# A change to a kernel

A Trainium2 kernel in Tile. Each change is traced through the code before it is run; then its result is given, and at the end why.

## The inputs

From the reference program:

~~~python
D_MODEL = 1024
BATCH = 1
SEQ = 256
DEPTH = 2
CHUNK = 64
Q_BLOCK = 128
HEAD_DIM = 64
A_HEADS = 4
B_HEADS = 8
C_HEADS = 8
IDX_HEADS = 4
IDX_DIM = 64
TOPK_MAX = 256
N_BRANCHES = 3
D_FF = 4 * D_MODEL
PLE_DIM = 256
ROPE_THETA = 10000.0
EPS = 1e-6
A_QK = A_HEADS * 2 * HEAD_DIM
A_V = A_HEADS * 2 * HEAD_DIM
A_WIDTH = A_V
B_WIDTH = B_HEADS * HEAD_DIM
C_WIDTH = C_HEADS * HEAD_DIM
IN_SPLITS = (A_QK, A_QK, A_V, B_WIDTH, B_WIDTH, B_WIDTH, C_WIDTH, C_WIDTH, C_WIDTH,
             IDX_HEADS * IDX_DIM, IDX_DIM, IDX_HEADS, N_BRANCHES * D_MODEL)
W_IN_COLS = (2 * A_QK + A_V + 3 * B_WIDTH + 3 * C_WIDTH + IDX_HEADS * IDX_DIM + IDX_DIM
             + IDX_HEADS + N_BRANCHES * D_MODEL)
CTX_LEN = 256
GRID_W = 64
N_MOD = 9
D_FF_2 = 2816
NORM_EPS = 1e-6
RWKV_HEAD = 64
D_RWKV = 3 * D_MODEL // 4
RWKV_HEADS = D_RWKV // RWKV_HEAD
DECAY_RANK = 64
ICLR_RANK = 64
GATE_RANK = 128
DECAY_SCALE = 0.606531
GN_EPS = 64e-5
D_FOURIER = D_MODEL // 4
FOURIER_GROUPS = 4
def setup_inputs(seed=0):
    out = dict(first_inputs(seed))
    for name, value in second_inputs(seed + 1).items():
        if name != "x":
            out[name + "_2"] = value
    return out
def setup_inputs(seed=0):
    import zlib
    import numpy as np
    out = dict(_drawn_inputs(seed))
    spreads = {}
    factors = {'c_q_norm': 8.0,
     'c_k_norm': 7.914,
     'idx_k_norm': 2.846,
     'ple_norm': 6.52,
     'ctx_2': 8.0,
     'c_ctx_2': 8.0,
     'ada_b_2': 4.86,
     'norm_g_2': 5.213,
     'e_w0_2': 3.122,
     'e_w_up_2': 4.432,
     'e_a0_2': 4.4,
     'e_k_k_2': 60.04,
     'e_k_a_2': 3.713,
     'e_gn_w_2': 182.437,
     'e_gn_b_2': 200.0,
     'o_conv_b_2': 64.0,
     'o_cnorm_g_2': 181.827,
     'o_pool_scale_2': 21.963}
    for name, (base, spread) in spreads.items():
        noise = np.random.default_rng([zlib.crc32(name.encode()), seed]).standard_normal(out[name].shape)
        drawn = base * np.exp(spread * noise) if base else spread * noise
        out[name] = __import__('jax').numpy.asarray(drawn.astype(out[name].dtype))
    for name, factor in factors.items():
        out[name] = (out[name] * factor).astype(out[name].dtype)
    return out
~~~

## The kernel

This version passes the check below. Parts that the changes do not touch are left out, as marked.

~~~python
import math
from contextlib import ExitStack
import numpy as np
import concourse.bass as bass
import concourse.tile as tile
from concourse import mybir
F32 = mybir.dt.float32
F32R = mybir.dt.float32r
BF = mybir.dt.bfloat16
I32 = mybir.dt.int32
AF = mybir.ActivationFunctionType
ALU = mybir.AluOpType
AX = mybir.AxisListType
PSUM = bass.MemoryType.PSUM
D = 1024
T = 256
KT = D // 128
EPS = 1e-6
NEG = -1.0e30
TOPK = 64
WCH = 2048
DECAY = 0.606531
GN_EPS = 64e-5
EV, EV_COLS = {}, 0
# ... lines 25 to 27 left out
OV, OV_COLS = {}, 0
for _n, _c in (("cw", 186), ("cb", 6), ("cg", 6), ("ps", 2)):
    OV[_n] = OV_COLS
    OV_COLS += _c
class Act:
    def __init__(s):
        s.hi, s.lo = [], []
class Core:
    NB4, NT2 = 25, 11
    def __init__(s, ctx, tc, a):
        s.ctx, s.tc, s.a, s.nc = ctx, tc, a, tc.nc
        s.uid = 0
        s.bg, s.busy = [], False
        s.cp = ctx.enter_context(tc.tile_pool(name="const", bufs=1))
        s.wp = ctx.enter_context(tc.tile_pool(name="wts", bufs=1))
        s.gp = ctx.enter_context(tc.tile_pool(name="gen", bufs=1))
        s.ps = ctx.enter_context(tc.tile_pool(name="psum", bufs=1, space=PSUM))
        s.consts()
    def mark(s, name):
        pass
    def probe(s, name, ap):
        if "dbg_" + name in s.a:
            s.nc.gpsimd.dma_start(s.a["dbg_" + name], ap)
    def nm(s, base):
        s.uid += 1
        return f"{base}_{s.uid}"
    def tl(s, pool, shape, tag, bufs=1, dt=F32):
        return pool.tile(shape, dt, tag=tag, bufs=bufs, name=s.nm(tag))
    @staticmethod
    def view(t, dims):
        n = int(np.prod(dims))
        t = t[:, :n]
        if len(dims) == 1:
            return t
        names = "abcdef"[:len(dims)]
        return t.rearrange("p (" + " ".join(names) + ") -> p " + " ".join(names), **dict(zip(names, dims)))
    def b4(s, *dims, dt=F32):
        return s.view(s.tl(s.gp, [128, 1024], "b4", s.NB4, dt), dims)
    def ring(s, tag, *dims):
        return s.view(s.tl(s.wp, [128, 1024], tag, {"raw": 4, "whi": 3, "wlo": 3}[tag], F32), dims)
    def t2(s, *dims, dt=F32):
        return s.view(s.tl(s.gp, [128, 576], "t2", s.NT2, dt), dims)
    def small(s, n, tag, bufs=4):
        return s.tl(s.gp, [128, n], tag, bufs)
    def bank(s, tag):
        n = {"acc": 4, "ws": 2, "sm": 2}[tag]
        return s.ps.tile([128, 512], F32, tag=tag, bufs=n, name=s.nm(tag))
    def cload(s, pool, name, shape, eng=None):
        t = pool.tile(shape, F32, tag=name, name="c_" + name)
        (eng or s.nc.gpsimd).dma_start(t, s.a[name])
        return t
    def consts(s):
        nc = s.nc
        s.x = s.cp.tile([128, 2, D], F32, name="x")
        nc.sync.dma_start(s.x, s.a["x"])
        s.ident = s.cload(s.cp, "ident", [128, 128])
        s.identb = s.cp.tile([128, 128], BF, name="identb")
        nc.vector.tensor_copy(s.identb, s.ident)
        s.half = s.cp.tile([128, 16], F32, name="neghalf")
        nc.vector.memset(s.half, -0.5)
        cT = s.cload(s.cp, "cT", [128, KT, 2])
        s.silu_c = s.cp.tile([128, KT, 2], F32, name="silu_c")
        nc.scalar.activation(s.silu_c, cT, AF.Silu)
        s.zb = s.cp.tile([128, 128], BF, name="zero_b")
        nc.vector.memset(s.zb, 0.0)
        s.mod_d = [s.tc.dram_tile([2, 9 * D], F32, name=f"mod_{i}") for i in range(2)]
    def split(s, hi, lo, src):
        s.nc.scalar.copy(hi, src)
        s.nc.vector.tensor_tensor(lo, src, hi.bitcast(F32), op=ALU.subtract)
    def raw(s, src):
        t = s.tl(s.wp, [128, WCH // 2], "raw", 4)
        n = int(np.prod(src.shape[1:]))
        t = t[:, :n]
        dst = t if len(src.shape) == 2 else s.view(t, src.shape[1:])
        s.nc.sync.dma_start(dst, src)
        return t
    def parts(s, src):
        raw = s.raw(src)
        m = raw.shape[1]
        hi = s.tl(s.wp, [128, WCH // 2], "whi", 3, F32R)[:, :m]
        lo = s.tl(s.wp, [128, WCH // 2], "wlo", 3, F32R)[:, :m]
        s.split(hi, lo, raw)
        return hi, lo
    def weights(s, src):
        m = src.shape[1] // 2
        w = [s.parts(src[:, h * m:(h + 1) * m]) for h in range(2)]
        s.tick()
        return w
    def tick(s):
        if s.busy:
            return
        s.busy = True
        for b in s.bg:
            b[2] += b[1]
            while b[2] >= 1:
                b[2] -= 1
                next(b[0], None)
        s.busy = False
    def background(s, gen, rate):
        s.bg.append([gen, rate, 0.0])
    def finish(s, gen, n=None):
        s.busy = True
        while n is None or n > 0:
            if next(gen, s) is s:
                break
            n = n - 1 if n is not None else None
        s.bg = [b for b in s.bg if b[0] is not gen or n is not None]
        s.busy = False
    @staticmethod
    def wk(w, j, nk, n):
        h, r = divmod(j, nk // 2)
        return tuple(t[:, r * n:(r + 1) * n] for t in w[h])
    def mm(s, out, lhsT, rhs, start=True, stop=True):
        s.nc.tensor.matmul(out, lhsT, rhs, start=start, stop=stop, skip_group_check=True)
    def mm3(s, out, ah, al, bh, bl, start, stop):
        s.mm(out, ah, bh, start, False)
        s.mm(out, ah, bl, False, False)
        s.mm(out, al, bh, False, stop)
    def xs(s, outs, X, w, kts, n, first, last):
        for j, kt in enumerate(kts):
            wh, wl = s.wk(w, j, len(kts), n)
            for tt in range(2):
                c = slice(tt * 128, tt * 128 + 128)
                s.mm3(outs[tt], X.hi[kt][:, c], X.lo[kt][:, c], wh, wl, first and j == 0, last and j == len(kts) - 1)
    def ws(s, out, X, w, nk, mb, nmb):
        c = slice(mb * 128, mb * 128 + 128)
        for kt in range(nk):
            wh, wl = s.wk(w, kt, nk, 128 * nmb)
            s.mm3(out, wh[:, c], wl[:, c], X.hi[kt], X.lo[kt], kt == 0, kt == nk - 1)
    def transposes(s, bk, src, n):
        for j in range(n):
            s.nc.tensor.transpose(bk[:, j * 128:(j + 1) * 128], src[:, j * 128:(j + 1) * 128], s.ident)
    def rstd(s, ss, n, width, eps=EPS):
        nc = s.nc
        v = s.small(16, "st_v")
        r = s.small(16, "st_r")
        nc.vector.tensor_scalar(v[:, :n], ss, 1.0 / width, eps, op0=ALU.mult, op1=ALU.add)
        nc.gpsimd.tensor_tensor(r[:, :n], v[:, :n], s.half[:, :n], op=ALU.pow)
        return r[:, :n]
    def norm_T(s, x, gain, shift=None, tag="acc"):
        nc = s.nc
        A = Act()
        H = [s.b4(4, T, dt=F32R) for h in range(2)]
        L = [s.b4(4, T, dt=F32R) for h in range(2)]
        A.hi = [H[k // 4][:, k % 4] for k in range(KT)]
        A.lo = [L[k // 4][:, k % 4] for k in range(KT)]
        for tt in range(2):
            xs = s.b4(D)
            ss = s.small(1, "nrm_ss")
            nc.scalar.activation(xs, x[tt], AF.Square, accum_out=ss)
            r = s.rstd(ss, 1, D)
            nc.vector.scalar_tensor_tensor(xs, x[tt], r, gain, op0=ALU.mult, op1=ALU.mult)
            if shift is not None:
                nc.vector.tensor_tensor(xs, xs, shift, op=ALU.add)
            for h in range(2):
                pt = s.bank(tag)
                s.transposes(pt, xs[:, 512 * h:], 4)
                c = slice(tt * 128, tt * 128 + 128)
                s.split(H[h][:, :, c], L[h][:, :, c], pt.rearrange("p (j t) -> p j t", t=128))
        return A
    @staticmethod
    def bcast(src, n):
        return bass.AP(tensor=src.tensor, offset=src.offset, ap=[[0, 128], [1, n]])
    def row(s, src, n=D):
        t = s.b4(n) if n > 576 else s.t2(n)
        s.nc.gpsimd.dma_start(t, s.bcast(src, n))
        return t
    def mod(s, i, r, m):
        return s.row(s.mod_d[i][r:r + 1, m * D:(m + 1) * D])
    def ada_steps(s):
        nc, a = s.nc, s.a
        for i in range(2):
            for g in range(5):
                nq = 4 if g < 4 else 2
                R = s.t2(512)
# ... lines 203 to 230 left out
    def ctx_steps(s):
# ... lines 232 to 234 left out
        for tt in range(2):
            nc.gpsimd.dma_start(xc[tt], a["ctx"][:, tt])
        X = s.norm_T(xc, s.mod(0, 1, 1), s.mod(0, 1, 0), "sm")
        gate = s.mod(0, 1, 2)
        yield
        for k0, k1 in ((0, 4), (4, 8), (8, 12), (12, 16), (16, 20), (20, 22)):
            F = Act()
# ... lines 242 to 262 left out
        X = s.norm_T(xc, s.mod(0, 1, 4), s.mod(0, 1, 3), "sm")
        yield
        s.zc = {}
        for _ in s.even_z(s.zc, X, False):
            yield
    def swiglu(s, src, X, hi, lo):
        nc = s.nc
        w = s.weights(src)
        bk = s.bank("ws").rearrange("p (j t) -> p j t", t=T)
        for b in range(2):
            s.ws(bk[:, b], X, w, KT, b, 2)
        u = s.t2(2, T)
        nc.scalar.activation(u[:, 0], bk[:, 0], AF.Silu)
        nc.vector.tensor_tensor(u[:, 1], u[:, 0], bk[:, 1], op=ALU.mult)
        s.split(hi, lo, u[:, 1])
    def gated(s, x, c, acc, gate):
        nc = s.nc
        for tt in range(2):
            t = s.t2(512)
            nc.vector.tensor_tensor(t, acc[tt], gate[:, c], op=ALU.mult)
            nc.gpsimd.tensor_tensor(x[tt][:, c], x[tt][:, c], t, op=ALU.add)
    def down(s, acc, fh, fl, w, first, last):
        for k in range(2):
            wh, wl = w[k]
            for tt in range(2):
                c = slice(tt * 128, tt * 128 + 128)
                for h in range(2):
                    o = slice(512 * h, 512 * h + 512)
                    s.mm3(acc[tt][h], fh[:, k, c], fl[:, k, c], wh[:, o], wl[:, o], first and k == 0, last and k == 1)
    def rope_setup(s, pool):
        nc, a = s.nc, s.a
        pi = pool.tile([128, 2], I32, name="pos_i")
        nc.gpsimd.dma_start(pi, a["positions"])
        pf = pool.tile([128, 2], F32, name="pos_f")
        nc.vector.tensor_copy(pf, pi)
        inv = pool.tile([128, 32], F32, name="inv")
        nc.gpsimd.dma_start(inv, a["inv_freq"])
        ang = pool.tile([128, 2, 32], F32, name="ang")
        for tt in range(2):
# ... lines 302 to 307 left out
        k = pool.tile([128, 2, 32], F32, name="turns")
# ... lines 309 to 314 left out
        s.cs = pool.tile([128, 2, 64], F32, name="rope_c")
        s.sn = pool.tile([128, 2, 64], F32, name="rope_s")
# ... lines 317 to 322 left out
    def rope_layer(s, i):
        nc = s.nc
        g = s.b4(5, 2, 64)
        nc.gpsimd.dma_start(g.rearrange("p b c d -> p (b c d)"), s.bcast(s.a["rope_gain"][i], 640))
        for tt in range(2):
            nc.vector.tensor_tensor(s.ropeA[:, :, tt], g[:, :, 0], s.cs[:, tt].unsqueeze(1).to_broadcast([128, 5, 64]), op=ALU.mult)
            nc.vector.tensor_tensor(s.ropeB[:, :, tt], g[:, :, 1], s.sn[:, tt].unsqueeze(1).to_broadcast([128, 5, 64]), op=ALU.mult)
    def rotate(s, src, nh, A, B, out, normed):
        nc = s.nc
        sq = s.t2(nh, 64)
# ... lines 333 to 344 left out
        nc.vector.tensor_tensor(sq, sq, A.unsqueeze(1).to_broadcast([128, nh, 64]), op=ALU.mult)
        nc.vector.tensor_tensor(out, sq, m, op=ALU.add)
    def head_T(s, tmv, n, out, tt):
        pt = s.bank("sm")
        s.transposes(pt, tmv, n)
        s.nc.scalar.copy(out[:, :, tt * 128:tt * 128 + 128], pt[:, :n * 128].rearrange("p (j t) -> p j t", t=128))
    def proj(s, src, X, n=512):
        acc = [s.bank("acc"), s.bank("acc")]
        for c in range(2):
            s.xs([t[:, :n] for t in acc], X, s.weights(src[c]), range(4 * c, 4 * c + 4), n, c == 0, c == 1)
        return acc
    def score_quad(s, q, k, mask, n, qt, sums):
        nc = s.nc
        K = 128 * (qt + 1)
# ... lines 359 to 366 left out
        for e in range(2):
# ... lines 368 to 370 left out
            E = s.t2(2, 256)
# ... lines 372 to 376 left out
    def prob_T(s, E, qt):
        nk = qt + 1
        pt = s.bank("sm")
        for j in range(2):
            s.transposes(pt[:, j * nk * 128:], E[:, j], nk)
        ET = s.t2(4, 128)
        n = 2 * nk
        s.nc.scalar.copy(ET[:, :n], pt[:, :n * 128].rearrange("p (j t) -> p j t", t=128))
        return ET
    def y_T(s, y, yT, qt):
        pt = s.bank("sm")
        s.transposes(pt, y, 4)
        c = slice(qt * 128, qt * 128 + 128)
        s.split(yT[0][:, :, c], yT[1][:, :, c], pt.rearrange("p (j t) -> p j t", t=128))
    def new_yT(s):
        return s.b4(4, T, dt=F32R), s.b4(4, T, dt=F32R)
    @staticmethod
    def as_act(yT):
        A = Act()
        A.hi, A.lo = ([t[:, j] for j in range(4)] for t in yT)
        return A
    def attn_a(s, q, k, v, lam, sub_g):
        nc = s.nc
        yT = s.new_yT()
        for qt in range(2):
            nk = qt + 1
            K = 128 * nk
            sums = s.small(8, "sums")
            rc = s.small(8, "sums")
            O = s.bank("acc")
            for n in (0, 4):
# ... lines 408 to 413 left out
                AT = s.prob_T(E0, qt)
# ... lines 415 to 429 left out
    def attn_c(s, q, k, v, masks):
        nc = s.nc
        yT = s.new_yT()
        for qt in range(2):
# ... lines 434 to 436 left out
            O = s.bank("acc")
            for n in (0, 4):
                Es = s.score_quad(q, k, masks[qt], n, qt, sums)
                for e in range(2):
                    ET = s.prob_T(Es[e], qt)
# ... lines 442 to 451 left out
    def select(s, iqT, ikT, iw):
        nc = s.nc
        masks = []
        for qt in range(2):
            K = 128 * (qt + 1)
# ... lines 457 to 479 left out
    def attn_b(s, q, k, v):
        nc = s.nc
        yT = s.new_yT()
        O = None
        for n in range(0, 8, 2):
# ... lines 485 to 492 left out
            for e in range(2):
# ... lines 494 to 504 left out
                if n % 4 == 0 and e == 0:
                    O = s.bank("sm").rearrange("p (j t) -> p j t", t=T)
# ... lines 507 to 513 left out
    def block1(s):
        nc, a, tc = s.nc, s.a, s.tc
        x = [s.x[:, tt] for tt in range(2)]
        with tc.tile_pool(name="b1c", bufs=1) as pc:
            s.rope_setup(pc)
            s.ropeA = pc.tile([128, 5, 2, 64], F32, name="ropeA")
            s.ropeB = pc.tile([128, 5, 2, 64], F32, name="ropeB")
            s.maskA = []
            for qt in range(2):
                K = 128 * (qt + 1)
                m = pc.tile([128, 256], BF, name=f"maskA{qt}")
# ... lines 525 to 529 left out
            s.maskB = pc.tile([128, 384], BF, name="maskB")
# ... lines 531 to 534 left out
            s.neg1 = pc.tile([128, 128], F32, name="neg1")
# ... lines 536 to 540 left out
        s.ev_pool = tc.tile_pool(name="b2e", bufs=1)
# ... lines 542 to 546 left out
    def mixer1(s, x, i):
# ... lines 548 to 552 left out
        X = s.norm_T(x, gain)
        s.fillat(i, "norm")
        s.rope_layer(i)
        A, B = s.ropeA, s.ropeB
# ... lines 557 to 568 left out
        acc = s.proj(a["w_idx"][i], X, 324)
# ... lines 570 to 572 left out
        for tt in range(2):
# ... lines 574 to 581 left out
        def qk(g, slot):
            acc = s.proj(a["w_proj"][i, g], X)
            out = s.b4(4, T)
            for tt in range(2):
                q = s.t2(8, 64)
                s.rotate(acc[tt].rearrange("p (h d) -> p h d", d=64), 8, A[:, slot, tt], B[:, slot, tt], q, True)
                s.head_T(q.rearrange("p h d -> p (h d)"), 4, out, tt)
            return out
        def val(g):
            acc = s.proj(a["w_proj"][i, g], X)
            out = s.b4(2, 512)
            for tt in range(2):
                nc.scalar.copy(out[:, tt], acc[tt])
            return out
        def fm(src, dst, scale=None):
            w = s.weights(src)
            bk = s.bank("ws").rearrange("p (j t) -> p j t", t=T)
            for j in range(2):
                s.ws(bk[:, j], X, w, KT, j, 2)
            if scale is None:
                nc.vector.tensor_copy(dst, bk)
            else:
                nc.scalar.activation(dst, bk, AF.Copy, scale=scale)
        def gates(br):
            out = [s.b4(4, T) for h in range(2)]
            for c in range(4):
                fm(a["w_gl"][i, br, c], out[c // 2][:, 2 * (c % 2):2 * (c % 2) + 2])
            return out
# ... lines 610 to 660 left out
        M = Act()
# ... lines 662 to 677 left out
    def mlp1(s, x, i):
        nc, a = s.nc, s.a
        s.mark(f"L{i} mlp")
        X = s.norm_T(x, s.row(a["mlp_norm"][i]))
        s.fillat(i, "mlp")
        acc = [[s.bank("acc") for n in range(2)] for tt in range(2)]
        pend = None
        NC = 16
        def down(c, fh, fl):
            s.down(acc, fh, fl, s.weights(a["w_down"][i, c]), c == 0, c == NC - 1)
        for c in range(NC):
# ... lines 689 to 704 left out
        for tt in range(2):
# ... lines 706 to 713 left out
        P = Act()
        P.hi, P.lo = [ph[:, 0], ph[:, 1]], [pl[:, 0], pl[:, 1]]
        X = s.norm_T(x, gain)
# ... lines 717 to 732 left out
    def half_ffn(s, x, i, off, name):
        nc, a = s.nc, s.a
        s.mark(f"ffn {name} {i}")
        X = s.norm_T(x, s.mod(i, 0, off + 1), s.mod(i, 0, off))
        s.fillat(i, name)
        gate = s.mod(i, 0, off + 2)
        acc = [[s.bank("acc") for n in range(2)] for tt in range(2)]
        NC = 11
        pend = None
        def down(c, fh, fl):
            s.down(acc, fh, fl, s.weights(a[name + "_down"][i, c]), c == 0, c == NC - 1)
        for c in range(NC):
# ... lines 745 to 752 left out
        for h in range(2):
            c = slice(512 * h, 512 * h + 512)
            s.gated(x, c, [acc[tt][h] for tt in range(2)], gate)
    def mix_out(s, x, src, O, gate):
        for h in range(2):
            acc = [s.bank("acc"), s.bank("acc")]
            for c in range(2):
                s.xs(acc, O, s.weights(src[h, c]), range(4 * c, 4 * c + 4), 512, c == 0, c == 1)
            s.gated(x, slice(512 * h, 512 * h + 512), acc, gate)
    def even_setup(s, pool):
        nc, a = s.nc, s.a
        s.ev = {}
        for n, sh in (("e_vec", [128, EV_COLS]), ("e_gup", [128, 768]),
                      ("maskG", [128, 128]), ("blk1", [128, 128]), ("blkm", [128, 128]), ("scan1", [128, T])):
            s.ev[n] = s.cload(pool, n, sh)
        s.S = pool.tile([128, 6, 2, 64], F32, name="S_state")
        nc.vector.memset(s.S, 0.0)
        s.mask4 = s.ev["maskG"].unsqueeze(1).to_broadcast([128, 4, 128])
    def vec(s, name, j=0):
        o = EV[name] + j
        return s.ev["e_vec"][:, o:o + 1]
    def shift(s, bk, dsts, mus):
        nc = s.nc
        nb = len(dsts)
        zp = s.t2(nb, T + 2)
        nc.gpsimd.memset(zp[:, :, 0:T + 2:T + 1], 0.0)
        nc.scalar.copy(zp[:, :, 1:T + 1], bk[:, :nb])
        d = s.t2(nb, T)
        nc.gpsimd.tensor_tensor(d, zp[:, :, 0:T], zp[:, :, 2:T + 2], op=ALU.add)
        nc.vector.scalar_tensor_tensor(d, d, 0.5, zp[:, :, 1:T + 1], op0=ALU.mult, op1=ALU.subtract)
        for j in range(nb):
            nc.vector.scalar_tensor_tensor(dsts[j], d[:, j], mus[:, j:j + 1], zp[:, j, 1:T + 1], op0=ALU.mult, op1=ALU.add)
    def even_z(s, z, X, lat):
        nc, a = s.nc, s.a
        z["lat"] = lat
        z["kv"] = [None] * 3
        mu = s.small(20, "mu", 2)
        nc.gpsimd.dma_start(mu, a["e_mu"])
        def chunk(c, dsts):
            w = s.weights(a["e_in"][c])
            bk = s.bank("ws").rearrange("p (j t) -> p j t", t=T)
            for j in range(len(dsts)):
                s.ws(bk[:, j], X, w, KT, j, 2)
            s.shift(bk, dsts, mu[:, 2 * c:2 * c + 2])
        lg = s.t2(2, T)
        z["low"], z["gd"] = lg[:, 0], lg[:, 1]
        chunk(0, [lg[:, j] for j in range(2 if lat else 1)])
        nc.scalar.activation(z["low"][0:64], z["low"][0:64], AF.Tanh)
        if lat:
            nc.scalar.activation(z["gd"], z["gd"], AF.Sigmoid)
            z["r"] = [None] * 3
        yield
        for b in range(3):
            kv = s.b4(2, 2, T)
            z["kv"][b] = kv
            for e in range(2):
                chunk(1 + 2 * b + e, [kv[:, 0, e], kv[:, 1, e]])
                yield
            if lat:
                r = s.t2(2, T)
                z["r"][b] = r
                chunk(7 + b, [r[:, 0], r[:, 1]])
                yield
    def rotbank(s, tags):
        cnt = [0]
        def bank():
            cnt[0] += 1
            return s.bank(tags[cnt[0] % len(tags)])
        return bank
    def rwkv_feat(s, z, b, tags, st):
        nc, a, lat = s.nc, s.a, z["lat"]
        s.mark(f"rwkv {lat} {b}")
        NCOL = 128 if lat else 64
        bank = s.rotbank(tags)
        kvf = z["kv"][b].rearrange("p a e t -> p (a e t)")
        K_ = [z["kv"][b][:, 0, e] for e in range(2)]
        KR, BKt, UV, G = [], [], [], []
        ZC = s.b4(32, 32)
        CT = ZC.rearrange("p (j d h c) n -> p j d h c n", j=2, d=2, h=2)
        gam = s.tl(s.gp, [128, 2, 2, 4], "gam", 2)
        low = s.t2(2, T)
        nc.gpsimd.dma_start(low, a["e_low"][:, :, 256 * b:256 * b + 256])
        tmp = s.ring if lat else lambda tag, *dims: s.b4(*dims)
        kq = tmp("wlo", 4, T)
        kks = [kq[:, 0], kq[:, 1]]
        for j in range(2):
            p = 2 * b + j
            kr, sq = kks[j], kq[:, 2 + j]
            nc.vector.tensor_scalar(kr, K_[j], s.vec("kk", p), None, op0=ALU.mult)
            nc.gpsimd.tensor_tensor(sq, kr, kr, op=ALU.mult)
            ps = bank()[:, :T]
            s.mm(ps, s.ev["blk1"], sq)
            nc.scalar.activation(sq, ps, AF.Sqrt)
            nc.vector.tensor_scalar(sq, sq, 1e-12, None, op0=ALU.max)
            nc.vector.reciprocal(sq, sq)
            nc.vector.tensor_tensor(kr, kr, sq, op=ALU.mult)
        yield
        vr = s.t2(64 + 2 * T)
        nc.gpsimd.memset(vr[:, 0:64], 0.0)
        nc.gpsimd.tensor_copy(vr[:, 64:], kvf[:, 4 * T - 1:2 * T - 1:-1])
        c4 = lambda t: t.rearrange("p (c t) -> p c t", t=64)
        if lat:
            st["coef"] = s.t2(2, T)
        for j in range(2):
            p = 2 * b + j
            BK = tmp("whi", 2, 4, 2, 64)
            KR.append(s.b4(2, 4, 2, 64))
            BKt.append(s.b4(2, 4, 128))
            UV.append(s.b4(2, 4, 2, 64))
            if lat:
                G.append([s.b4(2, 4, 128) for d in range(2)])
            else:
                t = s.b4(2, 2, 4, 64)
                G.append([t[:, d] for d in range(2)])
# ... lines 867 to 873 left out
            for d in range(2):
                rv = slice(None) if d == 0 else slice(None, None, -1)
                nc.scalar.activation(sga[:, d, 0, rv], pw[:, d], AF.Sigmoid, bias=s.vec("w0", 6 * d + p))
                nc.scalar.activation(sga[:, d, 1, rv], pa[:, d], AF.Sigmoid, bias=s.vec("a0", 6 * d + p))
            yield
            kds = s.t2(2, T)
            for d in range(2):
                rv = slice(None) if d == 0 else slice(None, None, -1)
                rc = (lambda t: c4(t)) if d == 0 else (lambda t: c4(t)[:, ::-1, ::-1])
                sg, ag = sga[:, d, 0], sga[:, d, 1]
                ce = s.t2(2, T)
# ... lines 885 to 900 left out
                nc.gpsimd.tensor_tensor(KR[j][:, d, :, 0], rc(kks[j]), c4(sg), op=ALU.mult)
                if lat:
                    nc.gpsimd.tensor_tensor(KR[j][:, d, :, 1], rc(z["r"][b][:, j]), c4(cu), op=ALU.mult)
                bkf = [BK[:, d, c].rearrange("p a t -> p (a t)") for c in range(4)]
# ... lines 905 to 917 left out
                for h in range(2):
                    nc.scalar.copy(CT[32:64, j, d, h], pcs[h])
                pt = bank()
                for c in range(4):
                    nc.tensor.transpose(pt[:, c * 128:(c + 1) * 128], bkf[c], s.ident)
                nc.scalar.copy(BKt[j][:, d], pt.rearrange("p (c m) -> p c m", m=128))
                vv = kvf[:, 2 * T - 64 + j * T:] if d == 0 else vr[:, (1 - j) * T:]
                pt = bank()
                for c in range(4):
                    nc.tensor.transpose(pt[:, c * 128:(c + 1) * 128], vv[:, c * 64:c * 64 + 128], s.ident)
                nc.scalar.copy(UV[j][64:128, d].rearrange("p c h i -> p c (h i)"), pt[64:128].rearrange("p (c m) -> p c m", m=128))
                yield
            if lat:
                cs = st["coef"][:, j]
                nc.gpsimd.tensor_tensor(cs, kds[:, 0], kds[:, 1, ::-1], op=ALU.add)
                nc.vector.scalar_tensor_tensor(cs, cs, s.vec("rk", p), z["r"][b][:, j], op0=ALU.mult, op1=ALU.mult)
        st.update(KR=KR, BKt=BKt, UV=UV, G=G, ZC=ZC, CT=CT, gam=gam)
    def rwkv_inv(s, z, b, tags, st):
        nc, lat = s.nc, z["lat"]
        bank = s.rotbank(tags)
        G, ZC, CT = st["G"], st["ZC"], st["CT"]
        s.mark(f"rwkv inv {lat} {b}")
        tmp = s.ring if lat else lambda tag, *dims: s.b4(*dims)
        Nt, LLt = tmp("whi", 32, 32), tmp("wlo", 32, 32)
        for j in range(2):
            for d in range(2):
                for B in range(2):
                    r = slice(32 * B, 32 * B + 32)
                    o = 8 * (2 * j + d)
                    nc.gpsimd.tensor_copy(Nt[r, o:o + 8], G[j][d][r].rearrange("p h c n -> p (h c) n")[:, :, r])
            yield
        for B in range(2):
            nc.vector.transpose(out=LLt[64 + 32 * B:96 + 32 * B].rearrange("p s t -> p t s"),
                                in_=Nt[32 * B:32 * B + 32].rearrange("p q t -> p t q"))
        ZX, LL = ZC[64:128], LLt[64:128]
        zf = ZX.rearrange("p a b -> p (a b)")
        nc.gpsimd.memset(zf, 0.0)
        nc.gpsimd.memset(zf[:, 0:1024:33], 1.0)
        ZZ = s.tl(s.wp, [128, 32, 64], "big", 2)
        nc.gpsimd.memset(ZZ[32:64, :, 0:32], 0.0)
        yield
        for q in range(31):
            n1, n2 = q + 1, 31 - q
            t = s.t2(256)[64:128, :n1 * n2].rearrange("p (c t) -> p c t", t=n2)
            nc.vector.tensor_tensor(t, ZX[:, 0:n1, q:q + 1].to_broadcast([64, n1, n2]),
                                    LL[:, q, q + 1:].unsqueeze(1).to_broadcast([64, n1, n2]), op=ALU.mult)
            nc.vector.tensor_tensor(ZX[:, 0:n1, q + 1:], ZX[:, 0:n1, q + 1:], t, op=ALU.subtract)
            if q in (6, 10, 14, 18, 22):
                yield
        nc.vector.transpose(out=ZZ[32:64, :, 32:64].rearrange("p q t -> p t q"), in_=ZX[32:64].rearrange("p s t -> p t s"))
        nc.vector.transpose(out=ZZ[64:96, :, 0:32].rearrange("p q s -> p s q"), in_=ZX[0:32])
        yield
        nc.vector.transpose(out=ZZ[0:32, :, 0:32].rearrange("p q t -> p t q"), in_=ZX[0:32].rearrange("p s t -> p t s"))
        CTv = CT.rearrange("p j d h c n -> p (j d h c) n")
        for step in range(2):
            for j in range(2):
                q = slice(16 * j, 16 * j + 16)
                pq = bank()[64 - 64 * step:96 - 64 * step].rearrange("p (q t) -> p q t", t=32)
                for e in range(16):
                    if step == 0:
                        s.mm(pq[:, e], CTv[32:64, 16 * j + e], ZZ[32:64, 16 * j + e, 32:64])
                    else:
                        s.mm(pq[:, e], ZZ[64:96, 16 * j + e, 0:32], ZZ[64:96, 16 * j + e, 32:64])
                if step == 0:
                    nc.scalar.copy(ZZ[64:96, q, 32:64], pq)
                else:
                    nc.vector.tensor_scalar(ZZ[0:32, q, 32:64], pq, -1.0, None, op0=ALU.mult)
            yield
        st["ZZ"] = ZZ
    def rwkv_chain(s, z, b, tags, st):
        nc, lat = s.nc, z["lat"]
        bank = s.rotbank(tags)
        KR, BKt, UV, G, ZZ, gam = (st[n] for n in ("KR", "BKt", "UV", "G", "ZZ", "gam"))
        s.mark(f"rwkv chain {lat} {b}")
        Zq = ZZ[0:64].rearrange("p (j d h c) t -> p j d h c t", j=2, d=2, h=2)
        Zv = [Zq[:, j] for j in range(2)]
        S = s.S[:, 2 * b:2 * b + 2]
        JD = [(j, d) for j in range(2) for d in range(2)]
        if lat:
            st["y"] = [s.t2(2, T) for d in range(2)]
        for c in range(4):
            Rn = s.t2(2, 2, 2, 64)
            prs = [bank()[0:64, 0:256].rearrange("p (j d i) -> p j d i", j=2, d=2) for h in range(2)]
            for h in range(2):
                for j, d in JD:
                    s.mm(prs[h][:, j, d], G[j][d][:, h, c, 0:64], UV[j][:, d, c, h], j == d == 0, False)
            for j, d in JD:
                for h in range(2):
                    r = slice(64 * h, 64 * h + 64)
                    s.mm(prs[h][:, j, d], KR[j][r, d, c, 0], S[r, j, d], False, j == d == 1)
            for h in range(2):
                nc.vector.tensor_scalar(Rn[0:64, h], prs[h], -1.0, None, op0=ALU.mult)
            yield
            for h in range(2):
                pu = bank()[0:64, 0:256].rearrange("p (j d i) -> p j d i", j=2, d=2)
                for j, d in JD:
                    s.mm(pu[:, j, d], Zv[j][:, d, h, c], Rn[0:64, h, j, d])
                for j in range(2):
                    nc.scalar.copy(UV[j][0:64, :, c, h], pu[:, j])
            yield
            if lat:
                pys = [bank()[64 * h:64 * h + 64, 0:256].rearrange("p (j d t) -> p j d t", j=2, d=2) for h in range(2)]
                for j, d in JD:
                    for h in range(2):
                        r = slice(64 * h, 64 * h + 64)
                        s.mm(pys[h][:, j, d], S[r, j, d], KR[j][r, d, c, 1], j == d == 0, False)
                for h in range(2):
                    r = slice(64 * h, 64 * h + 64)
                    for j, d in JD:
                        s.mm(pys[h][:, j, d], UV[j][:, d, c, h], G[j][d][:, h, c, 64:128], False, j == d == 1)
                    Y = st["y"]
                    nc.scalar.copy(Y[0][r, :, c * 64:c * 64 + 64], pys[h][:, :, 0])
                    nc.vector.tensor_copy(Y[1][r, :, 255 - c * 64:191 - c * 64 if c < 3 else None:-1], pys[h][:, :, 1])
            if lat and c == 3:
                break
            pS = bank()[:, 0:256].rearrange("p (j d i) -> p j d i", j=2, d=2)
            for j, d in JD:
                for h in range(2):
                    s.mm(pS[64 * h:64 * h + 64, j, d], BKt[j][:, d, c, 64 * h:64 * h + 64], UV[j][:, d, c, h])
            nc.vector.tensor_tensor(S, S, pS, op=ALU.add)
            nc.vector.tensor_tensor(S, S, gam[:, :, :, c].unsqueeze(3).to_broadcast([128, 2, 2, 64]), op=ALU.mult)
            yield
    def ctx_scan(s):
        for b in range(3):
            st = {}
            yield from s.rwkv_feat(s.zc, b, ["sm"], st)
            yield from s.rwkv_inv(s.zc, b, ["sm"], st)
            yield from s.rwkv_chain(s.zc, b, ["sm"], st)
        s.probe("Sc", s.S)
    def rwkv_out(s, z, b, tags, st):
        nc = s.nc
        s.mark(f"rwkv out {b}")
        bank = s.rotbank(tags)
        Y = st["y"]
        y, sq = s.t2(2, T), s.t2(2, T)
        fl = lambda t: t.rearrange("p j t -> p (j t)")
        nc.vector.tensor_tensor(y, Y[0], Y[1], op=ALU.add)
        pm = bank()
        s.mm(pm, s.ev["blkm"], fl(y))
        nc.vector.tensor_tensor(fl(y), fl(y), pm, op=ALU.subtract)
        nc.scalar.activation(sq, y, AF.Square)
        pv = bank()
        s.mm(pv, s.ev["blkm"], fl(sq))
        nc.vector.tensor_scalar(fl(sq), pv, GN_EPS, None, op0=ALU.add)
        nc.scalar.activation(sq, sq, AF.Sqrt)
        nc.vector.reciprocal(sq, sq)
        nc.vector.tensor_tensor(y, y, sq, op=ALU.mult)
        for j in range(2):
            p = 2 * b + j
            nc.vector.tensor_scalar(y[:, j], y[:, j], s.vec("gnw", p), s.vec("gnb", p), op0=ALU.mult, op1=ALU.add)
        pc = bank()
        s.mm(pc, s.ev["blk1"], fl(st["coef"]))
        nc.vector.tensor_tensor(sq, pc.rearrange("p (j t) -> p j t", t=T), z["kv"][b][:, 1], op=ALU.mult)
        nc.gpsimd.tensor_tensor(y, y, sq, op=ALU.add)
        pg = bank().rearrange("p (j t) -> p j t", t=T)
        for j in range(2):
            p = 2 * b + j
            s.mm(pg[:, j], s.ev["e_gup"][:, 128 * p:128 * p + 128], z["gd"])
        nc.vector.tensor_tensor(z["kv"][b][:, 0], y, pg, op=ALU.mult)
    def fourier(s, X):
        nc, a = s.nc, s.a
        s.mark("fourier")
        w = s.weights(a["e_four"])
        F = s.b4(2, 512)
        nc.gpsimd.dma_start(F, a["dft"])
        fo = s.t2(2, T)
        blk = s.t2(2, 128)
        nc.gpsimd.dma_start(blk, a["dftb"])
        pu = [s.bank("ws"), s.bank("ws")]
        s.xs([t[:, :256] for t in pu], X, w, range(8), 256, True, True)
        u = s.t2(2, 256)
        for tt in range(2):
            nc.scalar.copy(u[:, tt], pu[tt][:, :256])
        for f in range(2):
            p1 = s.bank("ws")
            for tt in range(2):
                s.mm(p1, u[:, tt, 128 * f:128 * f + 128], F[:, tt], tt == 0, tt == 1)
            w1 = s.t2(2, 256)
            nc.scalar.copy(w1.rearrange("p a t -> p (a t)"), p1)
            p2 = s.bank("ws")[:, :T]
            for e in range(2):
                s.mm(p2, blk[:, e], w1[:, e], e == 0, e == 1)
            nc.scalar.copy(fo[:, f], p2)
        return fo
    def even_lat(s, x, i):
        nc, a = s.nc, s.a
        s.mark("even z")
        X = s.norm_T(x, s.mod(i, 0, 4), s.mod(i, 0, 3))
        s.fillat(i, "even")
        tags = ["acc", "sm", "acc"]
        z = {}
        steps = s.even_z(z, X, True)
        next(steps)
        for b in range(3):
            for _ in range(3):
                next(steps)
        fo = s.fourier(X)
        sts = [{} for b in range(3)]
        run = lambda gen: [None for _ in gen]
        run(s.rwkv_feat(z, 0, tags, sts[0]))
        for b in range(3):
            run(s.rwkv_inv(z, b, tags, sts[b]))
            if b < 2:
                run(s.rwkv_feat(z, b + 1, tags, sts[b + 1]))
            run(s.rwkv_chain(z, b, tags, sts[b]))
            s.rwkv_out(z, b, tags, sts[b])
        gate = s.mod(i, 0, 5)
        s.mark("even out")
        O = Act()
        for b in range(4):
            src = z["kv"][b][:, 0] if b < 3 else fo
            oh, ol = s.t2(2, T, dt=F32R), s.t2(2, T, dt=F32R)
            s.split(oh, ol, src)
            O.hi += [oh[:, 0], oh[:, 1]]
            O.lo += [ol[:, 0], ol[:, 1]]
        s.mix_out(x, a["e_out"], O, gate)
    def odd(s, pool, x, i):
        nc, a = s.nc, s.a
        s.mark("odd")
        cst = {n: s.cload(pool, n, sh) for n, sh in (("o_vec", [128, OV_COLS]), ("pool_w", [128, 2, 64]), ("ones_c", [128, 128]))}
        ov = lambda n, j=0: cst["o_vec"][:, OV[n] + j:OV[n] + j + 1]
        X = s.norm_T(x, s.mod(i, 0, 4), s.mod(i, 0, 3))
        s.fillat(i, "odd")
        gate = s.mod(i, 0, 5)
        PAD = 15
        us = [s.t2(2, T + 2 * PAD) for e in range(3)]
# ... lines 1144 to 1146 left out
        cv = [s.b4(3, T) for e in range(2)]
        pss = s.bank("sm")[:, :T]
        for j in range(6):
            w = s.weights(a["o_in"][j])
            bk = s.bank("ws").rearrange("p (j t) -> p j t", t=T)
            for b in range(2):
                s.ws(bk[:, b], X, w, KT, b, 2)
            sg = s.t2(2, T)
            u, c = us[j // 2][:, j % 2], cv[j // 3][:, j % 3]
            nc.scalar.activation(sg[:, 0], bk[:, 1], AF.Sigmoid)
            nc.vector.tensor_tensor(u[:, PAD:PAD + T], sg[:, 0], bk[:, 0], op=ALU.mult)
            if j in (0, 3):
                pc = s.bank("acc")[:, :T]
                for k in range(31):
                    dg = s.t2(128)
                    nc.gpsimd.tensor_scalar(dg, s.ident, ov("cw", 31 * j + k), None, op0=ALU.mult)
                    s.mm(pc, dg, u[:, k:k + T], k == 0, k == 30)
                nc.scalar.activation(c, pc, AF.Identity, bias=ov("cb", j))
            else:
# ... lines 1166 to 1172 left out
        for tt in range(2):
# ... lines 1174 to 1178 left out
        for tt in range(2):
# ... lines 1180 to 1199 left out
        O = Act()
        oh = [s.b4(4, T, dt=F32R) for h in range(2)]
        ol = [s.b4(4, T, dt=F32R) for h in range(2)]
        O.hi = [oh[k // 4][:, k % 4] for k in range(8)]
        O.lo = [ol[k // 4][:, k % 4] for k in range(8)]
# ... lines 1205 to 1215 left out
    def block2(s, out):
# ... lines 1217 to 1225 left out
        with tc.tile_pool(name="b2o", bufs=1) as po:
# ... lines 1227 to 1230 left out
        for tt in range(2):
# ... lines 1232 to 1237 left out
    FILL = {(0, "wo"): 1, (0, "mlp"): 3, (0, "ple"): 3, (1, "start"): 3, (1, "idx"): 3, (1, "cq"): 3, (1, "ck"): 3,
            (1, "ak"): 3, (1, "gc"): 6, (1, "ga"): 6, (1, "gb"): 6}
    RATES = dict(ada=0.6, scan=1.35)
    def fillat(s, i, where):
        n = s.FILL.get((i, where), 0)
        if n:
            if (i, where) == (0, "wo"):
                s.finish(s.ada_gen, 24 - s.ada_done)
            s.finish(s.ctx_gen, n)
    def emit(s, out):
        s.ada_done = 0
        s.ada_gen = s.ada_steps()
        s.ctx_gen = s.ctx_steps()
        s.background(s.ada_gen, s.RATES["ada"])
        s.block1()
        s.block2(out)
def _kmaj(w, n):
    K, M = w.shape
    return w.reshape(K // 128, 128, M // n, n)
def xs_layout(w, n=512):
    t = _kmaj(w, n)
    return t.reshape(2, 4, 128, -1, n).transpose(3, 0, 2, 1, 4).reshape(-1, 2, 128, 4 * n)
def ws_layout(w, nmb=2):
    t = _kmaj(w, 128 * nmb)
    return t.transpose(2, 1, 0, 3).reshape(t.shape[2], 128, -1)
def down_layout(w):
    K, N = w.shape
    return w.reshape(K // 256, 2, 128, N).transpose(0, 2, 1, 3).reshape(K // 256, 128, 2 * N)
# ... lines 1266 to 1321 left out
    blk = lambda c: e[:, :, c * 128:(c + 1) * 128]
# ... lines 1323 to 1335 left out
    st = (n[:64, None] < n[None, :64]).astype(f32)
# ... lines 1337 to 1357 left out
        lo = np.maximum(t - wd // 2, 0)
        hi = np.minimum(t + (wd - 1 - wd // 2), T - 1)
# ... lines 1360 to 1365 left out
def kernel(**inputs):
    import concourse.bacc as bacc
    from concourse.bass_utils import run_bass_kernel_spmd
    arrays = {f"in_{k}": v for k, v in layout(inputs).items()}
    nc = bacc.Bacc("TRN2", target_bir_lowering=False, num_devices=1)
    a = {k[3:]: nc.dram_tensor(k, v.shape, mybir.dt.from_np(v.dtype), kind="ExternalInput").ap() for k, v in arrays.items()}
    out = nc.dram_tensor("out_0_dram", (T, D), F32, kind="ExternalOutput").ap()
    with tile.TileContext(nc) as tc, ExitStack() as ctx:
        Core(ctx, tc, a).emit(out)
    r = run_bass_kernel_spmd(nc, [arrays], core_ids=[0])
    return r.results[0]["out_0_dram"].reshape(1, T, D)
~~~

## The check

Each version is built for the chip and then run in the instruction-level simulator with its race detector on. The run must end, and the outputs must be finite and agree with the reference within bounds. A version can fail by a data race, a semaphore race, a deadlock, NaN or inf, wrong values, a read of memory that it has not written, or a refusal by the build. The simulator fills memory that was never written with NaN and refuses most reads of bytes that still belong to an earlier tile. Tile gives a tile its slot at its first write; tiles of one tag take their slots in the order in which the code first writes them, while other ready work may be reordered; a deadlock over slots is found when the kernel is built.

## Change 1, to the kernel above

~~~diff
--- before.py
+++ after.py
@@ -33,7 +33,7 @@
     def __init__(s):
         s.hi, s.lo = [], []
 class Core:
-    NB4, NT2 = 25, 11
+    NB4, NT2 = 25, 13
     def __init__(s, ctx, tc, a):
         s.ctx, s.tc, s.a, s.nc = ctx, tc, a, tc.nc
         s.uid = 0
@@ -123,6 +123,14 @@
                 b[2] -= 1
                 next(b[0], None)
         s.busy = False
+    @staticmethod
+    def weave(*streams):
+        live = [[g, n, 0] for g, n in streams]
+        while live:
+            e = min(live, key=lambda e: (e[2] + 0.5) / e[1])
+            e[2] += 1
+            if next(e[0], live) is live:
+                live.remove(e)
     def background(s, gen, rate):
         s.bg.append([gen, rate, 0.0])
     def finish(s, gen, n=None):
@@ -852,7 +860,7 @@
         nc.gpsimd.tensor_copy(vr[:, 64:], kvf[:, 4 * T - 1:2 * T - 1:-1])
         c4 = lambda t: t.rearrange("p (c t) -> p c t", t=64)
         if lat:
-            st["coef"] = s.t2(2, T)
+            cf = s.t2(2, T)
         for j in range(2):
             p = 2 * b + j
             BK = tmp("whi", 2, 4, 2, 64)
@@ -928,9 +936,13 @@
                 nc.scalar.copy(UV[j][64:128, d].rearrange("p c h i -> p c (h i)"), pt[64:128].rearrange("p (c m) -> p c m", m=128))
                 yield
             if lat:
-                cs = st["coef"][:, j]
+                cs = cf[:, j]
                 nc.gpsimd.tensor_tensor(cs, kds[:, 0], kds[:, 1, ::-1], op=ALU.add)
                 nc.vector.scalar_tensor_tensor(cs, cs, s.vec("rk", p), z["r"][b][:, j], op0=ALU.mult, op1=ALU.mult)
+        if lat:
+            pc = bank()
+            s.mm(pc, s.ev["blk1"], cf.rearrange("p j t -> p (j t)"))
+            nc.vector.tensor_tensor(z["kv"][b][:, 0], pc.rearrange("p (j t) -> p j t", t=T), z["kv"][b][:, 1], op=ALU.mult)
         st.update(KR=KR, BKt=BKt, UV=UV, G=G, ZC=ZC, CT=CT, gam=gam)
     def rwkv_inv(s, z, b, tags, st):
         nc, lat = s.nc, z["lat"]
@@ -994,7 +1006,7 @@
         S = s.S[:, 2 * b:2 * b + 2]
         JD = [(j, d) for j in range(2) for d in range(2)]
         if lat:
-            st["y"] = [s.t2(2, T) for d in range(2)]
+            Y = st["y"] = s.t2(2, T)
         for c in range(4):
             Rn = s.t2(2, 2, 2, 64)
             prs = [bank()[0:64, 0:256].rearrange("p (j d i) -> p j d i", j=2, d=2) for h in range(2)]
@@ -1025,9 +1037,13 @@
                     r = slice(64 * h, 64 * h + 64)
                     for j, d in JD:
                         s.mm(pys[h][:, j, d], UV[j][:, d, c, h], G[j][d][:, h, c, 64:128], False, j == d == 1)
-                    Y = st["y"]
-                    nc.scalar.copy(Y[0][r, :, c * 64:c * 64 + 64], pys[h][:, :, 0])
-                    nc.vector.tensor_copy(Y[1][r, :, 255 - c * 64:191 - c * 64 if c < 3 else None:-1], pys[h][:, :, 1])
+                    for d, y in enumerate((Y[r, :, c * 64:c * 64 + 64], Y[r, :, 255 - c * 64:191 - c * 64 if c < 3 else None:-1])):
+                        if c >= 2:
+                            nc.vector.tensor_tensor(y, y, pys[h][:, :, d], op=ALU.add)
+                        elif d == 0:
+                            nc.scalar.copy(y, pys[h][:, :, d])
+                        else:
+                            nc.vector.tensor_copy(y, pys[h][:, :, d])
             if lat and c == 3:
                 break
             pS = bank()[:, 0:256].rearrange("p (j d i) -> p j d i", j=2, d=2)
@@ -1048,39 +1064,36 @@
         nc = s.nc
         s.mark(f"rwkv out {b}")
         bank = s.rotbank(tags)
-        Y = st["y"]
-        y, sq = s.t2(2, T), s.t2(2, T)
+        y, sq = st["y"], s.t2(2, T)
         fl = lambda t: t.rearrange("p j t -> p (j t)")
-        nc.vector.tensor_tensor(y, Y[0], Y[1], op=ALU.add)
         pm = bank()
         s.mm(pm, s.ev["blkm"], fl(y))
         nc.vector.tensor_tensor(fl(y), fl(y), pm, op=ALU.subtract)
         nc.scalar.activation(sq, y, AF.Square)
+        yield
         pv = bank()
         s.mm(pv, s.ev["blkm"], fl(sq))
         nc.vector.tensor_scalar(fl(sq), pv, GN_EPS, None, op0=ALU.add)
         nc.scalar.activation(sq, sq, AF.Sqrt)
         nc.vector.reciprocal(sq, sq)
+        pg = bank().rearrange("p (j t) -> p j t", t=T)
+        for j in range(2):
+            p = 2 * b + j
+            s.mm(pg[:, j], s.ev["e_gup"][:, 128 * p:128 * p + 128], z["gd"])
+        yield
         nc.vector.tensor_tensor(y, y, sq, op=ALU.mult)
         for j in range(2):
             p = 2 * b + j
             nc.vector.tensor_scalar(y[:, j], y[:, j], s.vec("gnw", p), s.vec("gnb", p), op0=ALU.mult, op1=ALU.add)
-        pc = bank()
-        s.mm(pc, s.ev["blk1"], fl(st["coef"]))
-        nc.vector.tensor_tensor(sq, pc.rearrange("p (j t) -> p j t", t=T), z["kv"][b][:, 1], op=ALU.mult)
-        nc.gpsimd.tensor_tensor(y, y, sq, op=ALU.add)
-        pg = bank().rearrange("p (j t) -> p j t", t=T)
-        for j in range(2):
-            p = 2 * b + j
-            s.mm(pg[:, j], s.ev["e_gup"][:, 128 * p:128 * p + 128], z["gd"])
+        nc.gpsimd.tensor_tensor(y, y, z["kv"][b][:, 0], op=ALU.add)
         nc.vector.tensor_tensor(z["kv"][b][:, 0], y, pg, op=ALU.mult)
-    def fourier(s, X):
+        yield
+    def fourier(s, X, fo):
         nc, a = s.nc, s.a
         s.mark("fourier")
         w = s.weights(a["e_four"])
         F = s.b4(2, 512)
         nc.gpsimd.dma_start(F, a["dft"])
-        fo = s.t2(2, T)
         blk = s.t2(2, 128)
         nc.gpsimd.dma_start(blk, a["dftb"])
         pu = [s.bank("ws"), s.bank("ws")]
@@ -1088,49 +1101,69 @@
         u = s.t2(2, 256)
         for tt in range(2):
             nc.scalar.copy(u[:, tt], pu[tt][:, :256])
+        yield
+        w1 = [s.t2(2, 256) for f in range(2)]
         for f in range(2):
             p1 = s.bank("ws")
             for tt in range(2):
                 s.mm(p1, u[:, tt, 128 * f:128 * f + 128], F[:, tt], tt == 0, tt == 1)
-            w1 = s.t2(2, 256)
-            nc.scalar.copy(w1.rearrange("p a t -> p (a t)"), p1)
+            nc.scalar.copy(w1[f].rearrange("p a t -> p (a t)"), p1)
+        yield
+        for f in range(2):
             p2 = s.bank("ws")[:, :T]
             for e in range(2):
-                s.mm(p2, blk[:, e], w1[:, e], e == 0, e == 1)
+                s.mm(p2, blk[:, e], w1[f][:, e], e == 0, e == 1)
             nc.scalar.copy(fo[:, f], p2)
-        return fo
+        yield
     def even_lat(s, x, i):
         nc, a = s.nc, s.a
         s.mark("even z")
         X = s.norm_T(x, s.mod(i, 0, 4), s.mod(i, 0, 3))
         s.fillat(i, "even")
-        tags = ["acc", "sm", "acc"]
-        z = {}
+        z, fo = {}, s.t2(2, T)
         steps = s.even_z(z, X, True)
-        next(steps)
-        for b in range(3):
-            for _ in range(3):
-                next(steps)
-        fo = s.fourier(X)
-        sts = [{} for b in range(3)]
-        run = lambda gen: [None for _ in gen]
-        run(s.rwkv_feat(z, 0, tags, sts[0]))
-        for b in range(3):
-            run(s.rwkv_inv(z, b, tags, sts[b]))
-            if b < 2:
-                run(s.rwkv_feat(z, b + 1, tags, sts[b + 1]))
-            run(s.rwkv_chain(z, b, tags, sts[b]))
-            s.rwkv_out(z, b, tags, sts[b])
+        for _ in range(4):
+            next(steps)
+        def rest():
+            yield from steps
+            yield from s.fourier(X, fo)
+        wide, tight = ["acc", "sm", "acc"], ["sm", "ws"]
+        st = [{} for b in range(3)]
+        feat = lambda b: (s.rwkv_feat(z, b, wide, st[b]), 7)
+        inv = lambda b, tags: (s.rwkv_inv(z, b, tags, st[b]), 13)
+        chain = lambda b, tags: (s.rwkv_chain(z, b, tags, st[b]), 15)
+        outp = lambda b, tags: (s.rwkv_out(z, b, tags, st[b]), 3)
+        s.weave((rest(), 10), feat(0))
+        s.weave(inv(0, wide), feat(1))
+        s.weave(chain(0, wide), inv(1, wide))
+        s.weave(outp(0, wide), feat(2), chain(1, wide))
+        s.mark("even out")
         gate = s.mod(i, 0, 5)
-        s.mark("even out")
-        O = Act()
-        for b in range(4):
-            src = z["kv"][b][:, 0] if b < 3 else fo
+        src = lambda b: fo if b == 3 else z["kv"][b][:, 0]
+        acc = [[s.bank("acc") for h in range(2)] for tt in range(2)]
+        def mix(b):
             oh, ol = s.t2(2, T, dt=F32R), s.t2(2, T, dt=F32R)
-            s.split(oh, ol, src)
-            O.hi += [oh[:, 0], oh[:, 1]]
-            O.lo += [ol[:, 0], ol[:, 1]]
-        s.mix_out(x, a["e_out"], O, gate)
+            s.split(oh, ol, src(b))
+            for h in range(2):
+                w = s.parts(a["e_out"][h, b // 2][:, 1024 * (b % 2):1024 * (b % 2) + 1024])
+                for e in range(2):
+                    for tt in range(2):
+                        c = slice(tt * 128, tt * 128 + 128)
+                        n = slice(512 * e, 512 * e + 512)
+                        s.mm3(acc[tt][h], oh[:, e, c], ol[:, e, c], w[0][:, n], w[1][:, n], b == 3 and e == 0, b == 2 and e == 1)
+                yield
+        def early():
+            for b in (3, 0, 1):
+                yield from mix(b)
+        def tail():
+            yield from outp(1, tight)[0]
+            yield from early()
+        s.weave(inv(2, tight), (tail(), 9))
+        s.weave(chain(2, tight))
+        s.weave(outp(2, tight))
+        s.weave((mix(2), 2))
+        for h in range(2):
+            s.gated(x, slice(512 * h, 512 * h + 512), [acc[tt][h] for tt in range(2)], gate)
     def odd(s, pool, x, i):
         nc, a = s.nc, s.a
         s.mark("odd")
~~~

### Trace

1. The diff in order.
- `NT2` 11→13: two more slots of tag "t2", 2304 bytes each.
- `weave`: steps several generators by the least `(e[2]+0.5)/e[1]`.
- `rwkv_feat`: `st["coef"]` becomes local `cf`; the `blk1` matmul and its product move here and overwrite `kv[b][:, 0]`.
- `rwkv_chain`: one t2 tile `Y` replaces two; chunks c>=2 add into it.
- `rwkv_out`: now a generator; works in `st["y"]`; `pg` is made early and held over a yield.
- `fourier`: now a generator writing the given `fo`; two live `w1` tiles.
- `even_lat`: weaves; four "acc" banks accumulate the output projection in order b=3,0,1,2; later stages use tags "sm","ws".

2. Space. b4 25×4096=102400; t2 13×2304=29952; raw/whi/wlo 10×4096=40960; "big" 2×8192=16384; const is 8192+512+256+64+64+64+256=9408; printed small tags about 1088. That is 200192. The b2e pool: `e_gup` 3072, three masks 1536, `scan1` 1024, `S` 3072, `e_vec` a few hundred bytes at most by its printed names: about 8930, total near 209120. The Trainium skill's SBUF page gives about 208 KiB usable, 212992, leaving near 3.8 KiB. The b1c pool of block 1 is of like size from its printed tiles. Left-out small tags could add to this; the printed lines fit.

3. Do the weaves run each producer before its consumer? Four `next(steps)` give low/gd, kv[0] e=0, e=1, and r[0]. `feat(0)` then reads only those. `rest` yields six times for b=1,2 and three in `fourier`. Inv(0), feat(1) follow; chain(0) starts only after inv(0) has set `ZZ`; chain(1) after inv(1); outp(0) after chain(0). Generators start lazily, so the `st[n]` lookup in chain occurs after `st.update`. Order holds.

4. Does overwriting `kv[b][:, 0]` kill a k still needed? Readers of k are `K_`, `kks`, and the `vv` transposes, whose first 64 columns fall in k but whose rows 0:64 are not copied. All precede the new write in code, and Tile orders the write after reads. Chain and inv do not read kv; `rwkv_out` now wants exactly this product there. v in `[:, 1]` is untouched. The write has one PSUM input on VectorE, legal.

5. `Y` by hand. c=0: d=0 writes 0–63, d=1 writes 255–192. c=1: 64–127 and 191–128. c=2: d=0 adds onto 128–191, d=1 onto 127–64. c=3: 192–255, and `63:None:-1`. Each column is copied once before its one add, on both halves h. Shapes are [64,2,64] both sides; one operand in PSUM, same start partition 64h. No unwritten column is read.

6. Does "t2" run out? In the old feat(0), lg, r0, r1, r2, fo stood beside feat's set, so with 11 slots feat holds F≤6 (low, vr, coef, kds, ce and at most one hidden). First weave keys: rest at .05,.15,…; feat at .071,.214,…. R7 (.65, blk,u) and R8 (.75, two w1) precede F6 (.786). At F6: lg,r0,r1,r2,blk,w1,w1 =7, plus F≤6, is 13 at most; low is apparently already dead. `fo` is first written at R9, after F6's transients. Earlier, R6 has lg,r0,r1,r2,low,vr,cf,kds,zp,d =10.
Fourth weave: lg,r2,fo,y0,sq0,y1,Rn =7, plus 6 is 13, exactly `NT2`. Second weave: lg,r1,r2,fo plus 6 plus inv's `t` is 11. Every needed release lies earlier in the code, so no cycle.

7. "b4": kv 3, and per feat ZC 1, KR 2, BKt 2, UV 2, G 4 = 11. Weave 2 holds 3+11+11=25, equal to `NB4`; weave 4 holds 3+10+11=24, since state 0 was last read in chain(0) and state 1's ZC in inv(1). Weave 1 holds X 4, F 1, kv 3, 11 = 19. `gate` is written once state 1 is dead. Fits.

8. Rings in weave 1: `weights` needs two whi and two wlo at once; feat holds `kq` (wlo) and one `BK` (whi) across yields: 3 of 3 each. Raw is 4 with 2 used. The ring in which `sga` lives is in left-out lines 867–873; if it were wlo or whi, a fourth would be needed. Not decided by printed lines. In weave 2, Nt+BK and LLt+kq are two each; later mixes take one of each. "big" and "gam": two live at most.

9. PSUM slots. `ctx_scan` runs feat, inv and chain on "sm" alone, two banks, so apart from the latent-only `pys` pair each needs at most two live. Wide: `pg` holds one "acc" of four. Tight: prs is ws and sm, pys likewise two, pg one of ws; two of each exist. The four accumulators are first written in mix(3), after every wide stream has ended, and no later bank is "acc". No starvation follows.

10. Accumulation. `start` is true only at b==3,e==0, once per bank; mix order 3,0,1,2; `stop` at b==2,e==1. By the Trainium skill's PSUM page a start clears only its own bank, and no other group shares it. `e_out[h, b // 2]` columns `1024*(b%2)+512*e` are k-tile 2b+e, matching the old `O.hi` order. `w[0][:, n]` is 512 wide, as the bank.

11. `rwkv_out`: the GpSimd add has only SBUF operands, `y` and `kv`; the final product reads `pg` on VectorE. `pg` reads gd in lg, live to the end. Mix(1) follows outp(1) in `tail`; mix(2) follows outp(2). `w1[f]` is written before its read.

12. Weighing: no fault is shown. The riskiest points are the exact fits of 13 t2 slots, closed by the old bound of 11 in step 6, and the ring share in step 8, closed only for printed holders. A deadlock at build is the remaining risk; the forecast is a pass.

Verdict before the run: it passes the check (chance of passing: 77 in 100).

### Result

The version passed the check.

## Why change 1 passed

A near version deadlocked:

~~~text
DeadlockException: Deadlock detected!
Tile t2_3416_20213 (needed by I-20221, InstTensorScalarPtr from kernel.py::904) is waiting for a slot of tag 't2' of pool 'gen' (bufs=11); all of that tag's slots are held by t2_3043_18101, t2_3045_18104, t2_3164_18877, t2_3225_19197, t2_3380_20055, t2_3381_20056, t2_3387_20080, t2_3391_20099, t2_3392_20100, t2_3398_20149, t2_3417_20214.
If the tiles on a line above must be live at the same time, raise bufs= for their tag or give some of them another tag.
  line 1405, in kernel: with tile.TileContext(nc) as tc, ExitStack() as ctx:
~~~

From that version to this one (the hunks that bear on the fault; 3 others are left out):

~~~diff
--- before.py
+++ after.py
@@ -34,5 +34,5 @@
         s.hi, s.lo = [], []
 class Core:
-    NB4, NT2 = 25, 11
+    NB4, NT2 = 25, 13
     def __init__(s, ctx, tc, a):
         s.ctx, s.tc, s.a, s.nc = ctx, tc, a, tc.nc
@@ -861,5 +861,5 @@
         c4 = lambda t: t.rearrange("p (c t) -> p c t", t=64)
         if lat:
-            st["coef"] = s.t2(2, T)
+            cf = s.t2(2, T)
         for j in range(2):
             p = 2 * b + j
@@ -937,7 +937,11 @@
                 yield
             if lat:
-                cs = st["coef"][:, j]
+                cs = cf[:, j]
                 nc.gpsimd.tensor_tensor(cs, kds[:, 0], kds[:, 1, ::-1], op=ALU.add)
                 nc.vector.scalar_tensor_tensor(cs, cs, s.vec("rk", p), z["r"][b][:, j], op0=ALU.mult, op1=ALU.mult)
+        if lat:
+            pc = bank()
+            s.mm(pc, s.ev["blk1"], cf.rearrange("p j t -> p (j t)"))
+            nc.vector.tensor_tensor(z["kv"][b][:, 0], pc.rearrange("p (j t) -> p j t", t=T), z["kv"][b][:, 1], op=ALU.mult)
         st.update(KR=KR, BKt=BKt, UV=UV, G=G, ZC=ZC, CT=CT, gam=gam)
     def rwkv_inv(s, z, b, tags, st):
@@ -1003,5 +1007,5 @@
         JD = [(j, d) for j in range(2) for d in range(2)]
         if lat:
-            st["y"] = [s.t2(2, T) for d in range(2)]
+            Y = st["y"] = s.t2(2, T)
         for c in range(4):
             Rn = s.t2(2, 2, 2, 64)
@@ -1034,7 +1038,11 @@
                     for j, d in JD:
                         s.mm(pys[h][:, j, d], UV[j][:, d, c, h], G[j][d][:, h, c, 64:128], False, j == d == 1)
-                    Y = st["y"]
-                    nc.scalar.copy(Y[0][r, :, c * 64:c * 64 + 64], pys[h][:, :, 0])
-                    nc.vector.tensor_copy(Y[1][r, :, 255 - c * 64:191 - c * 64 if c < 3 else None:-1], pys[h][:, :, 1])
+                    for d, y in enumerate((Y[r, :, c * 64:c * 64 + 64], Y[r, :, 255 - c * 64:191 - c * 64 if c < 3 else None:-1])):
+                        if c >= 2:
+                            nc.vector.tensor_tensor(y, y, pys[h][:, :, d], op=ALU.add)
+                        elif d == 0:
+                            nc.scalar.copy(y, pys[h][:, :, d])
+                        else:
+                            nc.vector.tensor_copy(y, pys[h][:, :, d])
             if lat and c == 3:
                 break
@@ -1057,17 +1065,10 @@
         s.mark(f"rwkv out {b}")
         bank = s.rotbank(tags)
-        Y = st["y"]
-        y, sq = s.t2(2, T), s.t2(2, T)
+        y, sq = st["y"], s.t2(2, T)
         fl = lambda t: t.rearrange("p j t -> p (j t)")
-        nc.vector.tensor_tensor(y, Y[0], Y[1], op=ALU.add)
-        yield
         pm = bank()
         s.mm(pm, s.ev["blkm"], fl(y))
         nc.vector.tensor_tensor(fl(y), fl(y), pm, op=ALU.subtract)
         nc.scalar.activation(sq, y, AF.Square)
-        pc = bank()
-        s.mm(pc, s.ev["blk1"], fl(st["coef"]))
-        bonus = z["kv"][b][:, 0]
-        nc.vector.tensor_tensor(bonus, pc.rearrange("p (j t) -> p j t", t=T), z["kv"][b][:, 1], op=ALU.mult)
         yield
         pv = bank()
~~~

The place that failed is tag "t2", likely while `rwkv_feat` runs beside `rwkv_out` and `rwkv_chain`. The rule, from the message and Tile, is that a first write needs a free slot, and a tile frees its slot only after its last access.

The near version had 11 slots, all held when `t2_3416` was first needed, at a line inside the left-out part of `rwkv_feat`. `t2_3416` and its holder `t2_3417` are likely `kds` and `ce`, named back to back; the fourth weave is the likely place. There, `st["coef"]` lived until `rwkv_out`, the chain held two `st["y"]` tiles, and `rwkv_out` added its own `y` and `sq`.

Now `cf` dies with the `blk1` product written into `z["kv"][b][:, 0]`. `Y = st["y"] = s.t2(2, T)` is one tile with adds for `c >= 2`, and `y, sq = st["y"], s.t2(2, T)` reuses it. The fourth weave then holds `lg`, `r2`, `fo`, `y0`, `sq0`, `y1`, `Rn`, which is 7, plus at most 6 for feat: 13, equal to `NT2 = 25, 13`. Whether the two added slots alone, or the shorter lifetimes alone, would suffice was not run.

On a chip. No chip run of this version is shown, and a pass in the simulator leaves that open.

The trace in hindsight. The forecast was right. Step 6 decided it: the old schedule of 11 slots bounds feat at 6, and the fourth weave then needs at most 13. One false count stands in step 6: "R6 has lg,r0,r1,r2,low,vr,cf,kds,zp,d =10". `cf` is first written after feat's fourth yield, in the next feat step, while R6 runs before it, so 9 hold slots; the peak is unaffected. Step 2 left hidden small tags open, step 6 the unseen tiles of `rwkv_feat`, and step 8 the ring of `sga`; the pass settles for the build that space, slots and rings suffice.

To carry over. When generators sharing a slot tag are interleaved, count every tile live across each yield, and those live only within the running step, at the busiest weave against that tag's slots, including tiles kept in state for a later stage.
